# A change to a kernel

A Trainium2 kernel in raw Bass. Each change is traced through the code before it is run; then its result is given, and at the end why.

## The inputs

From the reference program:

~~~python
D_MODEL = 1024
BATCH = 1
SEQ = 1024
DEPTH = 1
CHUNK = 64
HEAD_DIM = 64
N_HEADS_A = 8
N_KV_A = 2
GROUP_A = N_HEADS_A // N_KV_A
N_HEADS_B = 8
WIDTH_A = N_HEADS_A * HEAD_DIM
KV_WIDTH_A = N_KV_A * HEAD_DIM
WIDTH_B = N_HEADS_B * HEAD_DIM
MIX_WIDTH = WIDTH_A + WIDTH_B
WINDOW = 128
WIN_CHUNKS = WINDOW // CHUNK
BAND = WIN_CHUNKS * CHUNK
NUM_BUCKETS = 32
MAX_DISTANCE = 128
Q_BLOCK = 128
EPS = 1e-6
NEG_INF = -1e30
IN_SIZES = (WIDTH_A, KV_WIDTH_A, KV_WIDTH_A, WIDTH_A, WIDTH_B, WIDTH_B, WIDTH_B, WIDTH_B, N_HEADS_B)
IN_WIDTH = sum(IN_SIZES)
SPLITS = tuple(int(v) for v in np.cumsum(IN_SIZES)[:-1])
kernel_name = "hymba_swa_sinks_fox_gated_hybrid"
_drawn_inputs = setup_inputs
def setup_inputs(seed: int = 0) -> dict:
    key = jax.random.key(seed)
    ks = jax.random.split(key, 12)
    f32 = jnp.float32
    x = jax.random.normal(ks[0], (BATCH, SEQ, D_MODEL), f32)
    norm_gain = 1.0 + 0.05 * jax.random.normal(ks[1], (DEPTH, D_MODEL), f32)
    w_in = jax.random.normal(ks[2], (DEPTH, D_MODEL, IN_WIDTH), f32) * D_MODEL ** -0.5
    b_forget = 1.0 + 0.1 * jax.random.normal(ks[3], (DEPTH, N_HEADS_B), f32)
    q_norm_a = 1.0 + 0.05 * jax.random.normal(ks[4], (DEPTH, HEAD_DIM), f32)
    k_norm_a = 1.0 + 0.05 * jax.random.normal(ks[5], (DEPTH, HEAD_DIM), f32)
    q_norm_b = 1.0 + 0.05 * jax.random.normal(ks[6], (DEPTH, HEAD_DIM), f32)
    k_norm_b = 1.0 + 0.05 * jax.random.normal(ks[7], (DEPTH, HEAD_DIM), f32)
    sinks = 0.5 * jax.random.normal(ks[8], (DEPTH, N_HEADS_A), f32)
    rel_bias_table = 0.5 * jax.random.normal(ks[9], (NUM_BUCKETS, N_HEADS_A), f32)
    w_out = jax.random.normal(ks[10], (DEPTH, MIX_WIDTH, D_MODEL), f32) * MIX_WIDTH ** -0.5
    return {"x": x, "norm_gain": norm_gain, "w_in": w_in, "b_forget": b_forget,
            "q_norm_a": q_norm_a, "k_norm_a": k_norm_a, "q_norm_b": q_norm_b, "k_norm_b": k_norm_b,
            "sinks": sinks, "rel_bias_table": rel_bias_table, "w_out": w_out}
def setup_inputs(seed=0):
    import zlib
    import numpy as np
    out = dict(_drawn_inputs(seed))
    spreads = {}
    factors = {'b_forget': 4.281,
     'q_norm_a': 8.0,
     'k_norm_a': 8.0,
     'q_norm_b': 6.853,
     'k_norm_b': 7.403,
     'sinks': 8.0,
     'rel_bias_table': 2.797}
    for name, (base, spread) in spreads.items():
        noise = np.random.default_rng([zlib.crc32(name.encode()), seed]).standard_normal(out[name].shape)
        drawn = base * np.exp(spread * noise) if base else spread * noise
        out[name] = __import__('jax').numpy.asarray(drawn.astype(out[name].dtype))
    for name, factor in factors.items():
        out[name] = (out[name] * factor).astype(out[name].dtype)
    return out
~~~

## The kernel

This version passes the check below. Parts that the changes do not touch are left out, as marked.

~~~python
from contextlib import ExitStack
import numpy as np
import concourse.bass as bass
from concourse import mybir
F32 = mybir.dt.float32
F32R = mybir.dt.float32r
BF16 = mybir.dt.bfloat16
ALU = mybir.AluOpType
ACT = mybir.ActivationFunctionType
AX = mybir.AxisListType
P = 128
SEQ = 1024
DM = 1024
HD = 64
NH = 8
WID = NH * HD
NT = SEQ // P
NK = DM // P
NP = NH // 2
PAIR = 2 * HD
CHUNK = 64
KEYS_A = 192
BUCKETS = 32
TOEP = 320
EPS = 1e-6
BIG = 1e30
KV = 2 * 2 * HD
QA, KA, GA, QB, KB, VB, GB, FB = 0, 512, 768, 1280, 1792, 2304, 2816, 3328
CHUNKS = [QA, QB, KB, VB, GA, GB]
BANKS = 4
TILE_B = [7, 1, 5, 3, 6, 0, 4, 2]
LAG = 2
def hybrid_layer(nc, x, norm_gain, w_in, b_forget, q_norm_a, k_norm_a, q_norm_b, k_norm_b,
                 sinks, rel_table, w_out, one_hot, toep_dram, c_dram, out):
    with ExitStack() as ctx:
        at = [16512]
        def place(name, shape, dt, offset=None):
            size = int(np.prod(shape[1:])) * (2 if dt == BF16 else 4)
            o = at[0] if offset is None else offset
            if offset is None:
                at[0] += (size + 31) // 32 * 32
            return nc.alloc_sbuf_tensor_at(name, shape, dt, offset=o)
        def region(size):
            o = at[0]
            at[0] += size
            return o
        def sem(name):
            return ctx.enter_context(nc.semaphore(name))
# ... lines 49 to 52 left out
        r_vb = region(16384)
        r_ka = region(8192)
        r_vabias = region(4096 + 6176)
        r_work = region(12288)
# ... lines 57 to 64 left out
        v_a = place("v_a", [P, NT, PAIR], F32, r_vabias)
# ... lines 66 to 72 left out
        fe = place("fe", [NH, SEQ], F32, r_qk + 16384 + 4096)
        f_ones = place("f_ones", [NH, SEQ], F32, r_qk + 16384 + 8192)
        c_row = place("c_row", [NH, SEQ], F32, r_qk + 16384 + 12288)
        sq = place("sq", [P, 2, 512], F32, r_work)
        qn = place("qn", [P, 4, 512], F32, r_work + 4096)
        ge = place("ge", [P, 2, 512], F32, r_work)
        gate_b = place("gate_b", [P, NT, 1024], F32, r_hhi)
        stq_a = place("stq_a", [P, SEQ], F32, r_vb)
        stk_a = place("stk_a", [P, SEQ], F32, r_vb + 4096)
        prob_a = place("prob_a", [P, 4, 256], F32, r_vb + 8192)
        pT_a = place("pT_a", [P, 2, 256], F32, r_vb + 12288)
        stb_a = place("stb_a", [P, 2, KEYS_A + 1], F32, r_vb + 14336)
        hT_spare = place("hT_spare", [P, NT, 2, 512], F32, r_hhi)
        q_raw = hT_spare[:, 0:2, 1, :]
        q_hl0 = place("q_hl0", [P, 2, 512], F32R, r_raw)
        k_hi0 = place("k_hi0", [P, 2, 512], F32R, r_raw + 4096)
        k_lo0 = place("k_lo0", [P, 2, 512], F32R, r_vabias + 4096)
        k_raw0 = place("k_raw0", [P, 2, 512], F32, r_vabias + 4096)
        hT_spare_r = place("hT_spare_r", [P, NT, 2, 512], F32R, r_hhi)
        q_hl = [q_hl0[:, :, :], hT_spare_r[:, 2:4, 1, :]]
        k_hi = [k_hi0[:, :, :], hT_spare_r[:, 4:6, 1, :]]
        k_lo = [k_lo0[:, :, :], hT_spare_r[:, 6:8, 1, :]]
        k_raw = [k_raw0[:, :, :], hT_spare[:, 6:8, 1, :]]
# ... lines 96 to 115 left out
        def columns(n):
            cols[0] += n
            return small[:, cols[0] - n:cols[0]]
# ... lines 119 to 126 left out
        ps = nc.alloc_psum_tensor("ps", [P, 8, 512], F32)
        def prob_b(u):
            n = (TILE_B[u % 8] + 1) * P
            return (prob_big if u % 2 == 0 else prob_small)[:, (u // 2) % 2, 0:n]
        def scores_b(u):
            b = 0 if u % 2 == 0 else 2 + (u // 2) % 2
            return ps[:, b:b + 2 - u % 2, :].rearrange("p b s -> p (b s)")
        def slot_b(u):
            return 8 * ((u // 8) % 2) + TILE_B[u % 8]
        def is_last(p):
            return isinstance(p, int) and p == NP
        s_x = [sem(f"x_in{i}") for i in range(4)]
# ... lines 139 to 143 left out
        s_ck, s_wo = sem("c_keys_in"), sem("wo_in")
# ... lines 145 to 150 left out
        s_proj, s_evac = sem("projected"), sem("projection_read")
        s_sq, s_ss, s_rt, s_rs = sem("squared"), sem("squares_summed"), sem("root_set"), sem("rstd_set")
        s_T, s_Te = sem("qk_turned"), sem("qk_stored")
        s_gsc = sem("gains_scaled")
        s_f, s_fT, s_fa, s_fd = sem("f_tok_set"), sem("f_turned"), sem("f_act"), sem("f_dve")
        s_tb, s_tbe, s_fl, s_fle, s_bias = (sem("toep_row_made"), sem("toep_row_set"), sem("bias_flipped"),
                                            sem("bias_read"), sem("bias_masked"))
        s_ge, s_gd = sem("gate_exp"), sem("gate_chain")
        s_padz = sem("prob_pad_zero")
        s_st = [sem("head0_staged"), sem("head1_staged")]
        s_qkhi, s_qklo = sem("q_k_hi_set"), sem("q_k_lo_set")
        s_S, s_L, s_E = sem("scores_made"), sem("scores_biased"), sem("exponentials_set")
        s_PT0, s_PT1 = sem("probs_turned0"), sem("probs_turned1")
        s_pa, s_pd = sem("probs_T_by_act"), sem("probs_T_by_dve")
        s_O, s_y = sem("pv_made"), sem("y_written")
        s_ee, s_dt, s_rd = sem("sink_exp"), sem("denominator_set"), sem("denominator_inverted")
        s_yo, s_ga = sem("y_unscaled"), sem("y_a_gated")
        s_wohi, s_wolo = sem("wo_hi_set"), sem("wo_lo_set")
        s_yT, s_yhi, s_ylo = sem("y_turned"), sem("yT_hi_set"), sem("yT_lo_set")
        s_op, s_osb = sem("out_made"), sem("out_added")
        block = ctx.enter_context(nc.Block())
        def f32(ap):
            return ap.bitcast(F32)
        def chunk_cols(n):
            return CHUNKS[n - 1]
        @block.sync
        def _(sp):
            def load_x(t):
                if t >= 4:
                    sp.wait_ge(s_xT, 2 * (t - 4) + 2)
                sp.dma_start(xs[:, t % 4, :], x[t * P:(t + 1) * P, :]).then_inc(s_x[t % 4], 16)
            def load_w(n, half):
                if n >= 1:
                    sp.wait_ge(s_wlo, NK * (n - 1) + 4 * half + 4)
                c = chunk_cols(n)
                sp.dma_start(w_raw[:, 4 * half:4 * half + 4, :],
                             w_in[512 * half:512 * half + 512, c:c + 512].rearrange("(k p) c -> p k c", p=P)
                             ).then_inc(s_w[half], 16)
            load_x(0)
            sp.dma_start(gain_row[:, :], norm_gain.partition_broadcast(P)).then_inc(s_gain, 16)
            for half in range(2):
                rows = w_in[512 * half:512 * half + 512, :]
                sp.dma_start(w_raw[:, 4 * half:4 * half + 4, 0:KV],
                             rows[:, KA:KA + KV].rearrange("(k p) c -> p k c", p=P)).then_inc(s_w[half], 16)
                sp.dma_start(w_raw[:, 4 * half:4 * half + 4, KV:KV + NH],
                             rows[:, FB:FB + NH].rearrange("(k p) c -> p k c", p=P)).then_inc(s_w[half], 16)
            for t in range(1, NT):
                load_x(t)
# ... lines 199 to 207 left out
            def head_rows(r):
                return slice(r * HD, (r + 1) * HD)
            def stage_a(p, r):
                rows = head_rows(r)
                for dst, src in ((stq_a[rows, :], qkT[rows, 0, bass.ds(p, 1), :]),
                                 (stk_a[rows, :], kTa[rows, bass.ds(p // 2, 1), :]),
                                 (stb_a[:, r, :], bias_a[:, bass.ds(p * 2 + r, 1), :])):
                    sp.dma_start(dst, src.rearrange("p a s -> p (a s)")).then_inc(s_st[r], 16)
            def stage_b(p, r):
                for half in range(2):
                    for dst, which in ((k_raw[r], 2), (q_raw, 1)):
                        src = qkT[head_rows(r), which, bass.ds(p, 1), :].rearrange("p a (c s) -> p (a c) s", c=2)
                        sp.dma_start(dst[head_rows(half), :, :], src).then_inc(s_st[r], 16)
                sp.dma_start(c_keys[:, r:r + 1, :], c_dram[bass.ds(p * 2 + r, 1), :].partition_broadcast(P)
                             ).then_inc(s_st[r], 16)
            def load_wo(k):
                sp.dma_start(wo_raw[:, :], w_out[bass.ds(k * P, P), :]).then_inc(s_wo, 16)
            for n in range(2, 4):
                load_w(n, 0)
# ... lines 227 to 234 left out
            with sp.Fori(1, NP) as p:
                for r in range(2):
                    sp.wait_ge(s_L, p * 16 + (8 * r - 8))
                    stage_a(p, r)
            load_w(6, 0)
            load_w(6, 1)
            sp.wait_ge(s_cw, 16)
            sp.wait_ge(s_wlo, 7 * NK)
            sp.wait_ge(s_proj, 6 * NT + 2)
            stage_b(0, 0)
            load_wo(0)
            sp.wait_ge(s_proj, 7 * NT)
            sp.wait_ge(s_qklo, 2)
            stage_b(0, 1)
            with sp.Fori(1, NP) as p:
                sp.wait_ge(s_L, p * 16 + 56)
                stage_b(p, 0)
                sp.wait_ge(s_wolo, p * 2 - 1)
                load_wo(p * 2 - 1)
                sp.wait_ge(s_L, p * 16 + 64)
                stage_b(p, 1)
                sp.wait_ge(s_wolo, p * 2)
                load_wo(p * 2)
            sp.wait_ge(s_wolo, NK - 1)
            load_wo(NK - 1)
            for t in range(NT):
                if t == 0:
                    for r in range(2):
                        sp.wait_ge(s_st[r], (48 + 80) * NP)
                if t >= 2:
                    sp.wait_ge(s_osb, 2 * (t - 2) + 2)
# ... lines 266 to 269 left out
            sp.wait_ge(s_osb, 2 * NT)
            sp.dma_start(out[(NT - 1) * P:, :], o_sb[:, (NT - 1) % 2, :]).then_inc(s_o[(NT - 1) % 2], 16)
            sp.wait_ge(s_o[0], 16 * NT // 2)
            sp.wait_ge(s_o[1], 16 * NT // 2)
        @block.gpsimd
        def _(pool):
            nc.gpsimd.memset(ident[:, :], 0.0).then_inc(s_zero, 1)
            nc.gpsimd.memset(flip[:, :], 0.0).then_inc(s_zero, 1)
            nc.gpsimd.memset(mask_h[:, :], 0.0).then_inc(s_zero, 1)
            nc.gpsimd.memset(prob_a[:, :, 0:CHUNK], 0.0).then_inc(s_padz, 1)
            pool.wait_ge(s_zero, 3)
            nc.gpsimd.affine_select(out=ident[:, :], in_=ident[:, :], compare_op=ALU.not_equal, fill=1.0,
                                    base=0, pattern=[[-1, P]], channel_multiplier=1).then_inc(s_cst, 1)
            nc.gpsimd.affine_select(out=flip[:, :], in_=flip[:, :], compare_op=ALU.not_equal, fill=1.0,
                                    base=-(P - 1), pattern=[[1, P]], channel_multiplier=1).then_inc(s_cst, 1)
            nc.gpsimd.affine_select(out=mask_h[:, :], in_=mask_h[:, :], compare_op=ALU.is_ge, fill=BIG,
                                    base=0, pattern=[[-1, P]], channel_multiplier=1).then_inc(s_cst, 1)
            pool.wait_ge(s_cst, 3)
            nc.gpsimd.tensor_copy(ident_h[:, :], ident[:, :]).then_inc(s_cst, 1)
            parts = pool.alloc_register("wo_parts")
            pool.reg_mov(parts, 16)
            pool.wait_ge(s_proj, 7 * NT)
            with pool.Fori(0, NK) as k:
                hi, lo = (w[:, bass.ds(k, 1), :].rearrange("p a c -> p (a c)") for w in (wo_hi, wo_lo))
                pool.wait_ge(s_wo, parts)
                pool.reg_add(parts, parts, 16)
                nc.gpsimd.tensor_copy(hi, wo_raw[:, :]).then_inc(s_wohi, 1)
                pool.wait_ge(s_wohi, k + 1)
                nc.gpsimd.tensor_tensor(lo, wo_raw[:, :], f32(hi), ALU.subtract).then_inc(s_wolo, 1)
        @block.scalar
        def _(act):
            for dst, src in ((g_raw[:, 0:1], q_norm_a), (g_raw[:, 1:2], q_norm_b), (g_raw[:, 2:3], k_norm_b),
                             (g_raw[:, 3:4], k_norm_a)):
                for half in range(2):
                    act.dma_start(dst[half * HD:(half + 1) * HD, :], src.rearrange("a d -> d a")).then_inc(s_small, 16)
            act.dma_start(sink[:, :], sinks.partition_broadcast(P)).then_inc(s_small, 16)
            act.dma_start(bf[:, :], b_forget.partition_broadcast(P)).then_inc(s_small, 16)
            act.dma_start(table[:, :], rel_table).then_inc(s_hot, 16)
            act.dma_start(hot[:, :], one_hot).then_inc(s_hot, 16)
            def split_hi(n, cols, ks):
                for k in ks:
                    if isinstance(n, int) and n == 0:
                        act.wait_ge(s_w[k // 4], 32)
                    else:
                        act.wait_ge(s_w[k // 4], n * 16 + 32)
                        if k < NK - 1:
                            act.wait_ge(s_wused, n * (NK - 1) + (k - NK + 2))
                        else:
                            act.wait_ge(s_proj, n * NT)
                    nc.scalar.copy(w_hi[:, k, 0:cols], w_raw[:, k, 0:cols]).then_inc(s_whi, 1)
            def square_x(t):
                act.wait_ge(s_x[t % 4], 16 * (t // 4 + 1))
                nc.scalar.activation(x_sq[:, :], xs[:, t % 4, :], ACT.Square,
                                     accum_out=x_ss[:, t:t + 1]).then_inc(s_xsq, 1)
                act.wait_ge(s_xsq, t + 1)
                if t == 0:
                    act.wait_ge(s_gsc, 1)
                nc.scalar.activation(x_rt[:, t:t + 1], x_ss[:, t:t + 1], ACT.Sqrt, scale=1.0 / DM,
                                     bias=eps_t[:, 0:1]).then_inc(s_xrt, 1)
            def hT_high(t):
                for b in range(2):
                    act.wait_ge(s_xT, 2 * t + b + 1)
                    nc.scalar.copy(hT_hi[:, t, 4 * b:4 * b + 4, :],
                                   ps[:, 6 + b, :].rearrange("p (k c) -> p k c", k=4)).then_inc(s_hhi, 1)
            def norm_roots(j, t, groups):
                act.wait_ge(s_proj, j + 1)
                if not (isinstance(j, int) and j < 2):
                    act.wait_ge(s_ss, j - 1)
                nc.scalar.activation(sq[:, t % 2, 0:groups * HD], ps[:, t % BANKS, 0:groups * HD],
                                     ACT.Square).then_inc(s_sq, 1)
                act.wait_ge(s_ss, j + 1)
                nc.scalar.activation(rt[:, t % 2, 0:groups], ss[:, t % 2, 0:groups], ACT.Sqrt, scale=1.0 / HD,
                                     bias=eps_t[:, 0:1]).then_inc(s_rt, 1)
            def store_ka(j):
                act.wait_ge(s_T, j + 1)
                nc.scalar.activation(kTa[:, :, j * P:(j + 1) * P],
                                     ps[:, 4 + j % 2, 0:2 * P].rearrange("p (g c) -> p g c", g=2),
                                     ACT.Copy, scale=g_sc[:, 3:4]).then_inc(s_Te, 1)
            def store_qk(which, j, t):
                act.wait_ge(s_T, j + 1)
                nc.scalar.activation(qkT[:, bass.ds(which, 1), :, t * P:(t + 1) * P].rearrange("p a b c -> p (a b) c"),
                                     ps[:, 4 + t % 2, :].rearrange("p (g c) -> p g c", g=NP),
                                     ACT.Copy, scale=g_sc[:, bass.ds(which, 1)]).then_inc(s_Te, 1)
# ... lines 353 to 401 left out
            def exp_scores(p, u, base, pr, slot):
                act.wait_ge(s_L, p * 16 + (base + u + 1))
                nc.scalar.activation(pr, pr, ACT.Exp, scale=-1.0, bias=mx[:, slot:slot + 1],
                                     accum_out=den[:, slot:slot + 1]).then_inc(s_E, 1)
            def exp_sink(p, g):
                nc.scalar.activation(es[:, 4 * g:4 * g + 4], mx[:, 4 * g:4 * g + 4], ACT.Exp,
                                     bias=sink[:, bass.ds(p * 2 + g // 2, 1)]).then_inc(s_ee, 1)
            def store_probs_a(p, u, first):
                act.wait_ge(s_PT0, p * 8 + (u // 2 + 1))
                if not (first and u < 2):
                    act.wait_ge(s_O, p * 16 + (u - 1))
                o = 0 if u % 8 else P
                nc.scalar.copy(pT_a[:, 0, o:256], ps[:, 4, o:256]).then_inc(s_pa, 1)
            def attend_a(p, first):
                for s in range(16):
                    if s % 2 == 0 and not (first and s < 2):
                        store_probs_a(p, s - 2, first)
                    c0 = 0 if s % 8 else CHUNK
                    exp_scores(p, s, 0, prob_a[:, s % 4, CHUNK + c0:256], s)
                    if s % 4 == 0 and s > 0:
                        exp_sink(p, s // 4 - 1)
                    if s == 0 and not first:
                        exp_sink(p - 1, 3)
            attend_a(0, True)
            with act.Fori(1, NP) as p:
                attend_a(p, False)
            store_probs_a(NP, -2, False)
            exp_sink(NP - 1, 3)
            def split_high(p, r, part):
                act.wait_ge(s_st[r], p * 80 + (48 * NP + 80))
                nc.scalar.copy((k_hi, q_hl)[part][r], (k_raw[r], q_raw)[part]).then_inc(s_qkhi, 1)
            split_hi(5, 512, range(NK))
            for t in range(2 * NT):
                if t == NT - 1:
                    split_hi(6, 512, [NK - 1])
                act.wait_ge(s_proj, 5 * NT + t + 1)
                if t >= 2:
                    act.wait_ge(s_evac, 5 * NT + t - 1)
                nc.scalar.activation(ge[:, t % 2, :], ps[:, t % BANKS, :], ACT.Sigmoid).then_inc(s_ge, 1)
                if t == NT + 5:
# ... lines 442 to 445 left out
            def store_probs_b(p, u):
                nb = min(4, TILE_B[u % 8] + 1)
                act.wait_ge(s_PT0, p * 16 + (32 + u + 1))
                act.wait_ge(s_O, p * 16 + (64 + u - 1))
                nc.scalar.copy(pT_b[:, u % 2, 0:nb, :],
                               ps[:, 4, 0:nb * P].rearrange("p (k c) -> p k c", k=nb)).then_inc(s_pa, 1)
            def attend_b(p, units):
                for u in units:
                    if not (u in (0, 1) and isinstance(p, int)):
                        store_probs_b(p, u - 2)
                    exp_scores(p, u, 64, prob_b(u), slot_b(u))
                    if u % 8 in (4, 5) and not is_last(p):
                        split_high(p, 0 if u < 0 else 1, u % 2)
# ... lines 459 to 472 left out
        def _(dve):
            nc.vector.memset(eps_t[:, :], EPS).then_inc(s_gsc, 1)
            def scale_gains():
                dve.wait_ge(s_small, 160)
                nc.vector.tensor_scalar(g_sc[:, 0:2], g_raw[:, 0:2], -(HD ** -0.5), None, ALU.mult)
                nc.vector.tensor_copy(g_sc[:, 2:4], g_raw[:, 2:4])
                nc.vector.tensor_scalar(bias_a[:, :, KEYS_A], sink[:, :], -1.0, None, ALU.mult).then_inc(s_gsc, 1)
            def split_lo(n, cols, ks):
                for k in ks:
                    dve.wait_ge(s_whi, n * NK + (k + 1))
                    nc.vector.tensor_tensor(w_lo[:, k, 0:cols], w_raw[:, k, 0:cols], f32(w_hi[:, k, 0:cols]),
                                            ALU.subtract).then_inc(s_wlo, 1)
            def norm_x(t):
                dve.wait_ge(s_xrt, t + 1)
                nc.vector.reciprocal(x_rs[:, t:t + 1], x_rt[:, t:t + 1]).then_inc(s_xrs, 1)
                dve.wait_ge(s_xrs, t + 1)
                if t == 0:
                    dve.wait_ge(s_gain, 16)
                nc.vector.scalar_tensor_tensor(out=xs[:, t % 4, :], in0=xs[:, t % 4, :], scalar=x_rs[:, t:t + 1],
                                               in1=gain_row[:, :], op0=ALU.mult, op1=ALU.mult).then_inc(s_xn, 1)
            def hT_low(t):
                for b in range(2):
                    dve.wait_ge(s_hhi, 2 * t + b + 1)
                    nc.vector.tensor_tensor(hT_lo[:, t, 4 * b:4 * b + 4, :],
                                            ps[:, 6 + b, :].rearrange("p (k c) -> p k c", k=4),
                                            f32(hT_hi[:, t, 4 * b:4 * b + 4, :]), ALU.subtract).then_inc(s_hlo, 1)
            def rstd(j, t, groups):
                dve.wait_ge(s_sq, j + 1)
                nc.vector.tensor_reduce(ss[:, t % 2, 0:groups],
                                        sq[:, t % 2, 0:groups * HD].rearrange("p (g d) -> p g d", d=HD),
                                        AX.X, ALU.add).then_inc(s_ss, 1)
                dve.wait_ge(s_rt, j + 1)
                nc.vector.reciprocal(rs[:, t % 2, 0:groups], rt[:, t % 2, 0:groups]).then_inc(s_rs, 1)
                dve.wait_ge(s_rs, j + 1)
            def scaled(j, t):
                rstd(j, t, NH)
                dve.wait_ge(s_T, j - 3)
                nc.vector.tensor_tensor(qn[:, t % 4, :].rearrange("p (g d) -> p g d", d=HD),
                                        ps[:, t % BANKS, :].rearrange("p (g d) -> p g d", d=HD),
                                        rs[:, t % 2, :].unsqueeze(2).to_broadcast([P, NH, HD]),
                                        ALU.mult).then_inc(s_evac, 1)
# ... lines 514 to 544 left out
            for t in range(NT):
# ... lines 546 to 550 left out
                if t == 1:
                    for half in range(2):
                        dve.wait_ge(s_fT, half + 1)
                        last = nc.vector.tensor_copy(fz[:, half * 512:half * 512 + 512], ps[0:NH, 6 + half, :])
                    last.then_inc(s_fd, 1)
# ... lines 556 to 559 left out
                if t == 4:
                    dve.wait_ge(s_fa, 2)
                    nc.vector.scalar_tensor_tensor(out=fz[:, :], in0=fz[:, :], scalar=0.0, in1=fe[:, :],
                                                   op0=ALU.min, op1=ALU.subtract).then_inc(s_fd, 1)
                    dve.wait_ge(s_fd, 3)
                    nc.vector.tensor_tensor_scan(c_row[:, :], f_ones[:, :], fz[:, :], 0.0,
# ... lines 566 to 572 left out
                if t == 5:
                    dve.wait_ge(s_fle, 4)
                    nc.vector.memset(bias_a[0:CHUNK, :, 2 * CHUNK:3 * CHUNK], BIG).then_inc(s_bias, 1)
                    nc.vector.memset(bias_a[CHUNK:P, :, 0:CHUNK], BIG).then_inc(s_bias, 1)
            with dve.Fori(2, 4) as n:
                for t in range(NT):
# ... lines 579 to 581 left out
                    if t == NT - 2:
                        split_lo(n + 1, 512, range(NK - 1))
            dve.wait_ge(s_padz, 1)
            scored = dve.alloc_register("scored")
            dve.reg_mov(scored, 1)
            def next_scores():
                dve.wait_ge(s_S, scored)
                dve.reg_add(scored, scored, 1)
            def head_of(which, p, r):
                return (qkT[:, which, bass.ds(p, 1), :].rearrange("p a s -> p (a s)")
                        .rearrange("p (t c) -> p t c", c=PAIR)[:, :, r * HD:(r + 1) * HD])
            def finish_a(p, g):
                c = slice(4 * g, 4 * g + 4)
                dve.wait_ge(s_ee, p * 4 + (g + 1))
                nc.vector.tensor_tensor(dt_[:, c], den[:, c], es[:, c], ALU.add).then_inc(s_dt, 1)
                dve.wait_ge(s_dt, p * 4 + (g + 1))
                nc.vector.reciprocal(rd[:, c], dt_[:, c]).then_inc(s_rd, 1)
                dve.wait_ge(s_rd, p * 4 + (g + 1))
                if g == 0:
                    dve.wait_ge(s_st[1], p * 48 + 48)
                dve.wait_ge(s_O, p * 16 + (4 * g + 4))
                o = ps[:, 6 + g % 2, :].rearrange("p (t c) -> p t c", t=4)[:, :, bass.ds((p // 2) * HD, HD)]
                nc.vector.tensor_tensor(head_of(0, p, g // 2)[:, 4 * (g % 2):4 * (g % 2) + 4, :], o,
                                        rd[:, c].unsqueeze(2).to_broadcast([P, 4, HD]), ALU.mult).then_inc(s_y, 1)
            def attend_a(p, first):
                for s in range(16):
                    if s % 4 == 3 and not (first and s < 7):
                        finish_a(p if s >= 7 else p - 1, (s // 4 - 1) % 4)
                    r, c0 = s // 8, 0 if s % 8 else CHUNK
                    if s % 8 == 0:
                        dve.wait_ge(s_st[r], p * 48 + 48)
                    if not (first and s < 4):
                        dve.wait_ge(s_PT0 if s % 2 == 0 else s_PT1, p * 8 + ((s - 4) // 2 + 1))
                    next_scores()
                    nc.vector.tensor_tensor_reduce(
                        prob_a[:, s % 4, CHUNK + c0:256], ps[:, s % 4, c0:KEYS_A], stb_a[:, r, c0:KEYS_A],
                        1.0, stb_a[:, r, KEYS_A:KEYS_A + 1], ALU.add, ALU.min, mx[:, s:s + 1]).then_inc(s_L, 1)
                    if s % 2 == 1 and not (first and s < 2):
                        store_probs_a(p, s - 2, first)
            def store_probs_a(p, u, first):
                dve.wait_ge(s_PT1, p * 8 + (u // 2 + 1))
                if not (first and u < 2):
                    dve.wait_ge(s_O, p * 16 + (u - 1))
                nc.vector.tensor_copy(pT_a[:, 1, :], ps[:, 5, 0:256]).then_inc(s_pd, 1)
            attend_a(0, True)
            with dve.Fori(1, NP) as p:
                attend_a(p, False)
            store_probs_a(NP, -1, False)
            finish_a(NP - 1, 3)
            def split_low(p, r, part):
                dve.wait_ge(s_qkhi, p * 4 + (2 * r + part + 1))
                rows = slice(0, P) if part == 0 else slice(HD, P)
                hi, raw = ((k_hi, q_hl)[part][r][rows, :, :], (k_raw[r], q_raw)[part][rows, :, :])
                lo = k_lo[r] if part == 0 else hi
                nc.vector.tensor_tensor(lo, raw, f32(hi), ALU.subtract).then_inc(s_qklo, 1)
            for t in range(NT):
                if t == NT - 1:
                    split_lo(5, 512, [NK - 1])
                dve.wait_ge(s_proj, 4 * NT + t + 1)
                nc.vector.tensor_copy(v_b[:, t, :], ps[:, t % BANKS, :]).then_inc(s_evac, 1)
                if t == NT - 2:
                    split_lo(5, 512, range(NK - 1))
            for t in range(2 * NT):
                e = ge[:, t % 2, :]
# ... lines 646 to 663 left out
            def finish_b(p, g):
                pair, r, odd = p if g >= 0 else p - 1, (g // 2) % 2, 1 - g % 2
                def own(tiles):
                    return tiles.rearrange("p (t o) d -> p t o d", o=2)[:, :, odd, :]
                dve.wait_ge(s_O, p * 16 + (64 + 4 * g + 4))
                d, q = (a[:, 8 * r:8 * r + 8].rearrange("p (t o) -> p t o", o=2)[:, :, odd] for a in (den, rd))
                nc.vector.reciprocal(q, d).then_inc(s_rd, 1)
                dve.wait_ge(s_rd, p * 4 + (4 * NP + g + 1))
                o = ps[:, 6 + g % 2, :].rearrange("p (t c) -> p t c", t=4)[:, :, r * HD:(r + 1) * HD]
                y = own(head_of(1, pair, r))
                nc.vector.tensor_tensor(y, o, q.unsqueeze(2).to_broadcast([P, 4, HD]), ALU.mult).then_inc(s_yo, 1)
                dve.wait_ge(s_yo, p * 4 + (g + 1))
                gate = own(gate_b[:, :, bass.ds(pair * PAIR + r * HD, HD)])
                nc.vector.tensor_tensor(y, y, gate, ALU.mult).then_inc(s_y, 1)
            def store_probs_b(p, u):
                nb = TILE_B[u % 8] - 3
                dve.wait_ge(s_PT1, p * 8 + (32 + u // 2 + 1))
                dve.wait_ge(s_O, p * 16 + (64 + u - 1))
                nc.vector.tensor_copy(pT_b[:, u % 2, 4:4 + nb, :],
                                      ps[:, 5, 0:nb * P].rearrange("p (k c) -> p k c", k=nb)).then_inc(s_pd, 1)
            def attend_b(p, units):
                for u in units:
                    lead = isinstance(p, int) and u >= 0
                    if u % 4 == 3 and not (lead and u < 7):
                        finish_b(p, (u - 7) // 4)
                    r, n = (u // 8) % 2, (TILE_B[u % 8] + 1) * P
                    if not (lead and u < 4):
                        dve.wait_ge(s_PT0, p * 16 + (32 + u - 3))
                        if u % 2 == 0:
                            dve.wait_ge(s_PT1, p * 8 + (32 + u // 2 - 1))
                    next_scores()
                    nc.vector.tensor_tensor_reduce(
                        prob_b(u), scores_b(u)[:, 0:n], c_keys[:, r, 0:n], 1.0, 3e38, ALU.add, ALU.min,
                        mx[:, slot_b(u):slot_b(u) + 1]).then_inc(s_L, 1)
                    if u % 2 == 0 and not (lead and u < 2):
                        store_probs_b(p, u - 2)
                    if u % 8 in (4, 5) and not is_last(p):
                        split_low(p, 0 if u < 0 else 1, u % 2)
            dve.wait_ge(s_evac, 7 * NT)
            attend_b(0, range(8))
            with dve.Fori(1, NP) as p:
                attend_b(p, range(-8, 8))
            attend_b(NP, range(-8, 0))
            store_probs_b(NP, -2)
            finish_b(NP, -1)
            for t in range(NT + 1):
                if t < NT:
                    for b in range(2):
                        dve.wait_ge(s_yhi, 2 * t + b + 1)
                        nc.vector.tensor_tensor(yT_lo[:, t % 2, 4 * b:4 * b + 4, :],
                                                ps[:, 4 + b, :].rearrange("p (k c) -> p k c", k=4),
                                                f32(yT_hi[:, t % 2, 4 * b:4 * b + 4, :]), ALU.subtract).then_inc(s_ylo, 1)
                if t >= 1:
                    r = t - 1
# ... lines 718 to 725 left out
        def _(pe):
            def turn(dst, src):
                return nc.tensor.transpose(dst, src, ident[:, :])
            def turn_x(t):
                pe.wait_ge(s_xn, t + 1)
                if t == 0:
                    pe.wait_ge(s_cst, 4)
                for b in range(2):
                    if t >= 1:
                        pe.wait_ge(s_hlo, 2 * (t - 1) + b + 1)
                    for k in range(4):
                        last = turn(ps[:, 6 + b, k * P:(k + 1) * P], xs[:, t % 4, (4 * b + k) * P:(4 * b + k + 1) * P])
                    last.then_inc(s_xT, 1)
            def project(n, t, j, cols, first):
                if not (first and t < BANKS):
                    pe.wait_ge(s_evac, j - BANKS + 1)
                for k in range(NK):
                    if t == 0:
                        pe.wait_ge(s_whi, n * NK + k + 1)
                        pe.wait_ge(s_wlo, n * NK + k + 1)
                    for i, (h, w) in enumerate(((hT_hi, w_hi), (hT_hi, w_lo), (hT_lo, w_hi))):
                        mm = nc.tensor.matmul(ps[:, t % BANKS, 0:cols], h[:, t, k, :], w[:, k, 0:cols],
                                              start=(k == 0 and i == 0), stop=(k == NK - 1 and i == 2))
                    if t == NT - 1 and k < NK - 1:
                        mm.then_inc(s_wused, 1)
                mm.then_inc(s_proj, 1)
            def turn_qk(j, t, blocks, early=False):
                pe.wait_ge(s_evac, j + 1)
                if not early:
                    pe.wait_ge(s_Te, j - 1)
                for g in range(blocks):
                    last = turn(ps[:, 4 + t % 2, g * P:(g + 1) * P], qn[:, t % 4, g * P:(g + 1) * P])
                last.then_inc(s_T, 1)
            for s in range(NT + 1):
                if s < NT:
                    turn_x(s)
                if s == 3:
                    pe.wait_ge(s_hot, 32)
                    pe.wait_ge(s_hlo, 8)
                    nc.tensor.matmul(ps[0:NH, 7, 0:TOEP], table[:, :], hot[:, :], start=True, stop=True).then_inc(s_tb, 1)
                    pe.wait_ge(s_tbe, 1)
                if s >= 1:
# ... lines 768 to 772 left out
            for t in range(NT):
# ... lines 774 to 785 left out
                if t in (3, 5):
# ... lines 787 to 789 left out
                    for i in range(t - 3, t - 1):
                        if t == 5:
                            pe.wait_ge(s_fle, i - 1)
                        nc.tensor.matmul(ps[:, 6 + i % 2, 0:2 * KEYS_A], flip[:, :],
                                         toep[:, 2 * i:2 * i + 2, :].rearrange("p h s -> p (h s)"),
                                         start=True, stop=True).then_inc(s_fl, 1)
            with pe.Fori(2, 4) as n:
                for t in range(NT):
                    j = n * NT + t
                    project(n, t, j, 512, False)
                    turn_qk(j - LAG, (t - LAG) % NT, NP)
            def scores_a(p, u, first):
                r, t = u // 8, u % 8
                k0, c0 = (t * P - CHUNK, 0) if t else (0, CHUNK)
                if t == 0:
                    pe.wait_ge(s_st[r], p * 48 + 48)
                if first and u < 4:
                    pe.wait_ge(s_evac, 3 * NT + 5 + u)
                else:
                    pe.wait_ge(s_L, p * 16 + (u - 3))
                nc.tensor.matmul(ps[:, u % 4, c0:KEYS_A], stq_a[r * HD:(r + 1) * HD, t * P:(t + 1) * P],
                                 stk_a[r * HD:(r + 1) * HD, k0:(t + 1) * P],
                                 start=True, stop=True).then_inc(s_S, 1)
            def turn_probs_a(p, u, first):
                pe.wait_ge(s_E, p * 16 + (u + 1))
                if first and u < 2:
                    pe.wait_ge(s_Te, 4 * NT - 1 + u)
                else:
                    pe.wait_ge(s_pa if u % 2 == 0 else s_pd, p * 8 + u // 2)
                for b in range(0 if u % 8 else 1, 2):
                    last = turn(ps[:, 4 + u % 2, b * P:(b + 1) * P], prob_a[:, u % 4, b * P:(b + 1) * P])
                last.then_inc(s_PT0 if u % 2 == 0 else s_PT1, 1)
            def weigh_a(p, u, first):
                t = u % 8
                pe.wait_ge(s_pa if u % 2 == 0 else s_pd, p * 8 + (u // 2 + 1))
                g = (u // 4) % 4
                if u % 4 == 0 and not (first and u < 8):
                    pe.wait_ge(s_y, p * 4 + (u // 4 - 1))
                for b in range(0 if t else 1, 2):
                    last = nc.tensor.matmul(ps[:, 6 + g % 2, (u % 4) * PAIR:(u % 4 + 1) * PAIR],
                                            pT_a[:, u % 2, b * P:(b + 1) * P], v_a[:, t - 1 + b, :],
                                            start=(b == 0 or t == 0), stop=(b == 1))
                last.then_inc(s_O, 1)
            def attend_a(p, first):
                for s in range(16):
                    scores_a(p, s, first)
                    if first and s < 2:
                        turn_qk(4 * NT - 2 + s, NT - 2 + s, NP)
                    else:
                        turn_probs_a(p, s - 2, first)
                    if not (first and s < 3):
                        weigh_a(p, s - 3, first)
            attend_a(0, True)
            with pe.Fori(1, NP) as p:
                attend_a(p, False)
            turn_probs_a(NP, -2, False)
            weigh_a(NP, -3, False)
            turn_probs_a(NP, -1, False)
            weigh_a(NP, -2, False)
            weigh_a(NP, -1, False)
            with pe.Fori(4, 7) as n:
                for t in range(NT):
                    project(n, t, n * NT + t, 512, False)
            def scores_b_made(p, u, lead):
                r, i = (u // 8) % 2, TILE_B[u % 8]
                if u % 8 == 0:
                    pe.wait_ge(s_qklo, p * 4 + (2 * (u // 8) + 2))
                if lead and u in (0, 1, 3):
                    pe.wait_ge(s_evac, 7 * NT - 2 + (u + 1) // 2)
                else:
                    pe.wait_ge(s_L, p * 16 + (64 + u - (1 if u % 2 == 0 else 3)))
                q = q_hl[r][:, i // 4, (i % 4) * P:(i % 4 + 1) * P]
                n, banks = (i + 1) * P, scores_b(u)
                for c in range(0, n, 512):
                    w = min(512, n - c)
                    for k in (k_hi, k_lo):
                        nc.tensor.matmul(banks[:, c:c + w], q, k[r][:, c // 512, 0:w],
                                         start=(k is k_hi), stop=(k is k_lo))
                nc.tensor.matmul(banks[:, i * P:n], ident_h[:, :], mask_h[:, :],
                                 start=False, stop=True, skip_group_check=True).then_inc(s_S, 1)
            def turn_probs_b(p, u):
                nb = TILE_B[u % 8] + 1
                pe.wait_ge(s_E, p * 16 + (64 + u + 1))
                pe.wait_ge(s_pa, p * 16 + (32 + u))
                for k in range(min(4, nb)):
                    last = turn(ps[:, 4, k * P:(k + 1) * P], prob_b(u)[:, k * P:(k + 1) * P])
                last.then_inc(s_PT0, 1)
                if nb > 4:
                    pe.wait_ge(s_pd, p * 8 + (32 + u // 2))
                    for k in range(4, nb):
                        last = turn(ps[:, 5, (k - 4) * P:(k - 3) * P], prob_b(u)[:, k * P:(k + 1) * P])
                    last.then_inc(s_PT1, 1)
            def weigh_b(p, u):
                i = TILE_B[u % 8]
                pe.wait_ge(s_pa, p * 16 + (32 + u + 1))
                if i > 3:
                    pe.wait_ge(s_pd, p * 8 + (32 + u // 2 + 1))
                if u % 4 == 0:
                    pe.wait_ge(s_y, p * 4 + (4 * NP + u // 4 - 1))
                pair = p if u >= 0 else p - 1
                o = ps[:, 6 + (u // 4) % 2, (i // 2) * PAIR:(i // 2 + 1) * PAIR]
                for k in range(i + 1):
                    last = nc.tensor.matmul(o, pT_b[:, u % 2, k, :], v_b[:, k, bass.ds(pair * PAIR, PAIR)],
                                            start=(k == 0), stop=(k == i))
                last.then_inc(s_O, 1)
            def attend_b(p, units):
                for u in units:
                    lead = isinstance(p, int) and u >= 0
                    scores_b_made(p, u, lead)
                    if not (lead and u < 2):
                        turn_probs_b(p, u - 2)
                    if not (lead and u < 3):
                        weigh_b(p, u - 3)
# ... lines 903 to 911 left out
            def turn_y(t):
                for b in range(2):
                    if t >= 1:
                        pe.wait_ge(s_ylo, 2 * (t - 1) + b + 1)
                    for k in range(4):
                        last = turn(ps[:, 4 + b, k * P:(k + 1) * P], qkT[:, b, k, t * P:(t + 1) * P])
                    last.then_inc(s_yT, 1)
# ... lines 919 to 936 left out
def bucket_one_hot():
    rel = np.arange(TOEP) - (KEYS_A - 1)
    half, exact = BUCKETS // 2, BUCKETS // 4
    n = np.abs(rel)
    f = np.float32
    large = exact + (np.log(np.maximum(n, 1).astype(f) / f(exact)) / f(np.log(16.0)) * f(half - exact)).astype(np.int32)
    bucket = np.where(rel > 0, half, 0) + np.where(n < exact, n, np.minimum(large, half - 1))
    return (bucket[None, :] == np.arange(BUCKETS)[:, None]).astype(np.float32)
def kernel(**inputs):
# ... lines 946 to 954 left out
    args = [nc.dram_tensor(n, a.shape, F32, kind="ExternalInput").ap() for n, a in arrays.items()]
    toep_dram = nc.dram_tensor("toep_rows", (NH, TOEP), F32).ap()
    c_dram = nc.dram_tensor("c_rows", (NH, SEQ), F32).ap()
    out = nc.dram_tensor("out_0_dram", (SEQ, DM), F32, kind="ExternalOutput").ap()
# ... lines 959 to 962 left out
~~~

## The check

Each version is built for the chip and then run in the instruction-level simulator with its race detector on. The run must end, and the outputs must be finite and agree with the reference within bounds. A version can fail by a data race, a semaphore race, a deadlock, NaN or inf, wrong values, a read of memory that it has not written, or a refusal by the build. The simulator fills memory that was never written with NaN and refuses most reads of bytes that still belong to an earlier tile.

## Change 1, to the kernel above

~~~diff
--- before.py
+++ after.py
@@ -79,9 +79,9 @@
         gate_b = place("gate_b", [P, NT, 1024], F32, r_hhi)
         stq_a = place("stq_a", [P, SEQ], F32, r_vb)
         stk_a = place("stk_a", [P, SEQ], F32, r_vb + 4096)
-        prob_a = place("prob_a", [P, 4, 256], F32, r_vb + 8192)
-        pT_a = place("pT_a", [P, 2, 256], F32, r_vb + 12288)
-        stb_a = place("stb_a", [P, 2, KEYS_A + 1], F32, r_vb + 14336)
+        prob_a = place("prob_a", [P, 4, 256], F32, r_work)
+        pT_a = place("pT_a", [P, 4, 256], F32, r_vb + 8192)
+        stb_a = place("stb_a", [P, 2, KEYS_A + 1], F32, r_vb + 12288)
         hT_spare = place("hT_spare", [P, NT, 2, 512], F32, r_hhi)
         q_raw = hT_spare[:, 0:2, 1, :]
         q_hl0 = place("q_hl0", [P, 2, 512], F32R, r_raw)
@@ -158,7 +158,7 @@
         s_ge, s_gd = sem("gate_exp"), sem("gate_chain")
         s_padz = sem("prob_pad_zero")
         s_st = [sem("head0_staged"), sem("head1_staged")]
-        s_qkhi, s_qklo = sem("q_k_hi_set"), sem("q_k_lo_set")
+        s_khi, s_klo, s_qhi, s_qlo = sem("k_hi_set"), sem("k_lo_set"), sem("q_hi_set"), sem("q_lo_set")
         s_S, s_L, s_E = sem("scores_made"), sem("scores_biased"), sem("exponentials_set")
         s_PT0, s_PT1 = sem("probs_turned0"), sem("probs_turned1")
         s_pa, s_pd = sem("probs_T_by_act"), sem("probs_T_by_dve")
@@ -244,14 +244,14 @@
             stage_b(0, 0)
             load_wo(0)
             sp.wait_ge(s_proj, 7 * NT)
-            sp.wait_ge(s_qklo, 2)
+            sp.wait_ge(s_qlo, 1)
             stage_b(0, 1)
             with sp.Fori(1, NP) as p:
-                sp.wait_ge(s_L, p * 16 + 56)
+                sp.wait_ge(s_L, p * 16 + 57)
                 stage_b(p, 0)
                 sp.wait_ge(s_wolo, p * 2 - 1)
                 load_wo(p * 2 - 1)
-                sp.wait_ge(s_L, p * 16 + 64)
+                sp.wait_ge(s_L, p * 16 + 65)
                 stage_b(p, 1)
                 sp.wait_ge(s_wolo, p * 2)
                 load_wo(p * 2)
@@ -276,7 +276,6 @@
             nc.gpsimd.memset(ident[:, :], 0.0).then_inc(s_zero, 1)
             nc.gpsimd.memset(flip[:, :], 0.0).then_inc(s_zero, 1)
             nc.gpsimd.memset(mask_h[:, :], 0.0).then_inc(s_zero, 1)
-            nc.gpsimd.memset(prob_a[:, :, 0:CHUNK], 0.0).then_inc(s_padz, 1)
             pool.wait_ge(s_zero, 3)
             nc.gpsimd.affine_select(out=ident[:, :], in_=ident[:, :], compare_op=ALU.not_equal, fill=1.0,
                                     base=0, pattern=[[-1, P]], channel_multiplier=1).then_inc(s_cst, 1)
@@ -286,16 +285,40 @@
                                     base=0, pattern=[[-1, P]], channel_multiplier=1).then_inc(s_cst, 1)
             pool.wait_ge(s_cst, 3)
             nc.gpsimd.tensor_copy(ident_h[:, :], ident[:, :]).then_inc(s_cst, 1)
-            parts = pool.alloc_register("wo_parts")
-            pool.reg_mov(parts, 16)
-            pool.wait_ge(s_proj, 7 * NT)
-            with pool.Fori(0, NK) as k:
+            pool.wait_ge(s_ss, 4 * NT)
+            nc.gpsimd.memset(prob_a[:, :, 0:CHUNK], 0.0).then_inc(s_padz, 1)
+            parts, staged0, staged1, q_his, q_los = (pool.alloc_register(n) for n in ("wo_parts", "staged0", "staged1", "q_his", "q_los"))
+            for q, first in ((parts, 32), (staged0, 48 * NP + 160), (staged1, 48 * NP + 160), (q_his, 3), (q_los, 3)):
+                pool.reg_mov(q, first)
+            def wait_next(semaphore, q, step, known):
+                if known is None:
+                    pool.wait_ge(semaphore, q)
+                    pool.reg_add(q, q, step)
+                else:
+                    pool.wait_ge(semaphore, known)
+            def split_q(r, known=True):
+                wait_next(s_st[r], (staged0, staged1)[r], 80, 48 * NP + 80 if known else None)
+                nc.gpsimd.tensor_copy(q_hl[r], q_raw).then_inc(s_qhi, 1)
+                wait_next(s_qhi, q_his, 1, r + 1 if known else None)
+                low = q_hl[r][HD:P, :, :]
+                nc.gpsimd.tensor_tensor(low, q_raw[HD:P, :, :], f32(low), ALU.subtract).then_inc(s_qlo, 1)
+                wait_next(s_qlo, q_los, 1, r + 1 if known else None)
+            def split_wo(k):
                 hi, lo = (w[:, bass.ds(k, 1), :].rearrange("p a c -> p (a c)") for w in (wo_hi, wo_lo))
-                pool.wait_ge(s_wo, parts)
-                pool.reg_add(parts, parts, 16)
+                wait_next(s_wo, parts, 16, 16 * (k + 1) if isinstance(k, int) else None)
                 nc.gpsimd.tensor_copy(hi, wo_raw[:, :]).then_inc(s_wohi, 1)
                 pool.wait_ge(s_wohi, k + 1)
                 nc.gpsimd.tensor_tensor(lo, wo_raw[:, :], f32(hi), ALU.subtract).then_inc(s_wolo, 1)
+            split_q(0)
+            pool.wait_ge(s_proj, 7 * NT)
+            split_q(1)
+            split_wo(0)
+            with pool.Fori(1, NP) as p:
+                split_q(0, False)
+                split_wo(p * 2 - 1)
+                split_q(1, False)
+                split_wo(p * 2)
+            split_wo(NK - 1)
         @block.scalar
         def _(act):
             for dst, src in ((g_raw[:, 0:1], q_norm_a), (g_raw[:, 1:2], q_norm_b), (g_raw[:, 2:3], k_norm_b),
@@ -408,10 +431,10 @@
                                      bias=sink[:, bass.ds(p * 2 + g // 2, 1)]).then_inc(s_ee, 1)
             def store_probs_a(p, u, first):
                 act.wait_ge(s_PT0, p * 8 + (u // 2 + 1))
-                if not (first and u < 2):
-                    act.wait_ge(s_O, p * 16 + (u - 1))
+                if not (first and u < 4):
+                    act.wait_ge(s_O, p * 16 + (u - 3))
                 o = 0 if u % 8 else P
-                nc.scalar.copy(pT_a[:, 0, o:256], ps[:, 4, o:256]).then_inc(s_pa, 1)
+                nc.scalar.copy(pT_a[:, u % 4, o:256], ps[:, 4, o:256]).then_inc(s_pa, 1)
             def attend_a(p, first):
                 for s in range(16):
                     if s % 2 == 0 and not (first and s < 2):
@@ -427,9 +450,9 @@
                 attend_a(p, False)
             store_probs_a(NP, -2, False)
             exp_sink(NP - 1, 3)
-            def split_high(p, r, part):
+            def split_high(p, r, half):
                 act.wait_ge(s_st[r], p * 80 + (48 * NP + 80))
-                nc.scalar.copy((k_hi, q_hl)[part][r], (k_raw[r], q_raw)[part]).then_inc(s_qkhi, 1)
+                nc.scalar.copy(k_hi[r][:, half, :], k_raw[r][:, half, :]).then_inc(s_khi, 1)
             split_hi(5, 512, range(NK))
             for t in range(2 * NT):
                 if t == NT - 1:
@@ -605,8 +628,8 @@
                                         rd[:, c].unsqueeze(2).to_broadcast([P, 4, HD]), ALU.mult).then_inc(s_y, 1)
             def attend_a(p, first):
                 for s in range(16):
-                    if s % 4 == 3 and not (first and s < 7):
-                        finish_a(p if s >= 7 else p - 1, (s // 4 - 1) % 4)
+                    if s % 4 == 0 and not (first and s < 8):
+                        finish_a(p if s >= 8 else p - 1, (s // 4 - 2) % 4)
                     r, c0 = s // 8, 0 if s % 8 else CHUNK
                     if s % 8 == 0:
                         dve.wait_ge(s_st[r], p * 48 + 48)
@@ -620,20 +643,19 @@
                         store_probs_a(p, s - 2, first)
             def store_probs_a(p, u, first):
                 dve.wait_ge(s_PT1, p * 8 + (u // 2 + 1))
-                if not (first and u < 2):
-                    dve.wait_ge(s_O, p * 16 + (u - 1))
-                nc.vector.tensor_copy(pT_a[:, 1, :], ps[:, 5, 0:256]).then_inc(s_pd, 1)
+                if not (first and u < 4):
+                    dve.wait_ge(s_O, p * 16 + (u - 3))
+                nc.vector.tensor_copy(pT_a[:, u % 4, :], ps[:, 5, 0:256]).then_inc(s_pd, 1)
             attend_a(0, True)
             with dve.Fori(1, NP) as p:
                 attend_a(p, False)
+            finish_a(NP - 1, 2)
             store_probs_a(NP, -1, False)
             finish_a(NP - 1, 3)
-            def split_low(p, r, part):
-                dve.wait_ge(s_qkhi, p * 4 + (2 * r + part + 1))
-                rows = slice(0, P) if part == 0 else slice(HD, P)
-                hi, raw = ((k_hi, q_hl)[part][r][rows, :, :], (k_raw[r], q_raw)[part][rows, :, :])
-                lo = k_lo[r] if part == 0 else hi
-                nc.vector.tensor_tensor(lo, raw, f32(hi), ALU.subtract).then_inc(s_qklo, 1)
+            def split_low(p, r, half):
+                dve.wait_ge(s_khi, p * 4 + (2 * r + half + 1))
+                nc.vector.tensor_tensor(k_lo[r][:, half, :], k_raw[r][:, half, :], f32(k_hi[r][:, half, :]),
+                                        ALU.subtract).then_inc(s_klo, 1)
             for t in range(NT):
                 if t == NT - 1:
                     split_lo(5, 512, [NK - 1])
@@ -697,8 +719,8 @@
                         mx[:, slot_b(u):slot_b(u) + 1]).then_inc(s_L, 1)
                     if u % 2 == 0 and not (lead and u < 2):
                         store_probs_b(p, u - 2)
-                    if u % 8 in (4, 5) and not is_last(p):
-                        split_low(p, 0 if u < 0 else 1, u % 2)
+                    if u % 8 in (5, 6) and not is_last(p):
+                        split_low(p, 0 if u < 0 else 1, (u + 1) % 2)
             dve.wait_ge(s_evac, 7 * NT)
             attend_b(0, range(8))
             with dve.Fori(1, NP) as p:
@@ -827,7 +849,7 @@
                     pe.wait_ge(s_y, p * 4 + (u // 4 - 1))
                 for b in range(0 if t else 1, 2):
                     last = nc.tensor.matmul(ps[:, 6 + g % 2, (u % 4) * PAIR:(u % 4 + 1) * PAIR],
-                                            pT_a[:, u % 2, b * P:(b + 1) * P], v_a[:, t - 1 + b, :],
+                                            pT_a[:, u % 4, b * P:(b + 1) * P], v_a[:, t - 1 + b, :],
                                             start=(b == 0 or t == 0), stop=(b == 1))
                 last.then_inc(s_O, 1)
             def attend_a(p, first):
@@ -837,23 +859,24 @@
                         turn_qk(4 * NT - 2 + s, NT - 2 + s, NP)
                     else:
                         turn_probs_a(p, s - 2, first)
-                    if not (first and s < 3):
-                        weigh_a(p, s - 3, first)
+                    if not (first and s < 4):
+                        weigh_a(p, s - 4, first)
             attend_a(0, True)
             with pe.Fori(1, NP) as p:
                 attend_a(p, False)
-            turn_probs_a(NP, -2, False)
-            weigh_a(NP, -3, False)
-            turn_probs_a(NP, -1, False)
-            weigh_a(NP, -2, False)
-            weigh_a(NP, -1, False)
+            for u in (-2, -1):
+                turn_probs_a(NP, u, False)
+                weigh_a(NP, u - 2, False)
+            for u in (-2, -1):
+                weigh_a(NP, u, False)
             with pe.Fori(4, 7) as n:
                 for t in range(NT):
                     project(n, t, n * NT + t, 512, False)
             def scores_b_made(p, u, lead):
                 r, i = (u // 8) % 2, TILE_B[u % 8]
                 if u % 8 == 0:
-                    pe.wait_ge(s_qklo, p * 4 + (2 * (u // 8) + 2))
+                    pe.wait_ge(s_qlo, p * 2 + (u // 8 + 1))
+                    pe.wait_ge(s_klo, p * 4 + (2 * (u // 8) + 2))
                 if lead and u in (0, 1, 3):
                     pe.wait_ge(s_evac, 7 * NT - 2 + (u + 1) // 2)
                 else:
~~~

### Trace

1. Hunks, in order.
 - `prob_a` moves to `r_work`; `pT_a` gets 4 slots at `r_vb + 8192`; `stb_a` moves to `r_vb + 12288`.
 - `s_qkhi, s_qklo` become `s_khi, s_klo, s_qhi, s_qlo`.
 - The sync queue waits on `s_qlo` 1 and on `s_L` `p*16+57` and `p*16+65`.
 - The Pool pad memset moves behind `s_ss`; Pool gains `split_q` and five registers; `split_wo` is partly peeled.
 - ACT: `store_probs_a` uses slot `u % 4` and `s_O` `u-3`; `split_high` works on halves of k.
 - DVE: `finish_a` runs at s%4==0; its store uses 4 slots; there is an extra tail `finish_a(NP - 1, 2)`; `split_low` works on k halves at u%8 in (5,6).
 - PE: `weigh_a` lags by 4 with slot `u % 4`; the tail is reordered; `scores_b_made` waits on `s_qlo` and `s_klo`.

2. Bytes. `prob_a` is 4*256*4 = 4096 at `r_work`, exactly over `sq` and `ge` (4096 each); `qn` starts at +4096. `pT_a` covers `r_vb` 8192..12288 and `stb_a` takes 2*193*4 = 1544, ending at 13832 of 16384. `stq_a` and `stk_a` end at 8192. No overlap inside the phase.

3. Does the pad memset race with `sq`? `s_ss` rises once per normalised tile, and `rstd(j, ...)` waits through j+1. Chunks 0..3 give j = 0..31, so `pool.wait_ge(s_ss, 4 * NT)` needs 32, the reduction that reads the last `sq`. The DVE wait on `s_padz` comes after that tile and before attention, so the producer is not blocked by its consumer. `chunk0_tile` is partly unseen, but `act.wait_ge(s_ss, j + 1)` fixes the numbering.

4. Does `ge` overwrite live `prob_a`? The first Sigmoid waits `s_proj` 41, a matmul after all PE turns of attention A. The Trainium skill's TensorE page says matmuls start and complete in program order, so every transpose read of `prob_a` is over. DVE's writes precede those reads through `s_L` and `s_E`. Closed.

5. `v_b` covers `pT_a` with tiles 4 and 5, and `stb_a` with tile 6. Tile 4 waits `s_proj` 37, after all `weigh_a`; the `stb_a` readers are earlier DVE instructions, and PE's turns waited for their `s_L`. Earlier tenants of `r_vb` and the first staging wait sit partly in left-out lines; no printed line shows a conflict.

6. `pT_a` reuse. Store u overwrites slot u%4, last read by weigh u-4. The wait `p*16 + (u - 3)` counts weighs 0..u-4: u=4 at p=0 needs 1; u=15 at p=3 needs 60. The guard `first and u < 4` skips only first uses. With u%8==0 columns 0:128 are unwritten, but `weigh_a` then starts at b=1, and slot 0 at u=4 is fully rewritten (o=0). No stale or unwritten read.

7. Does the later weigh deadlock against `finish_a`? DVE g order: s=8 gives 0, s=12 gives 1, s=0 gives (0-2)%4 = 2 of p-1, s=4 gives 3 of p-1.
 - p=0, s=8: `s_O` 4 needs weigh 3 at PE s=7. That needs scores 7 (`s_L` 4), turn 5 (`s_E` 6) and `s_pd` 2 from store 3 at DVE s=5. All precede. `s_ee` 1 needs exp 4, so `s_L` 5; DVE has issued 8.
 - p=0, s=12: `s_O` 8 needs weigh 7 at PE s=11 and store 7 at DVE s=9.
 - p=1, s=0: `s_O` 12 needs weigh 11 at PE s=15, whose turn 13 needs `s_E` 14 and `s_pd` 6 (store 11, DVE s=13). Met.
 - p=1, s=4: `s_O` 16 needs weigh -1 at PE s=3 and store -1 at DVE s=1. `s_ee` 4 comes after exp 16. Met.

8. Banks 6/7. weigh 8 waits `s_y` 1 (g=0 read at DVE s=8, PE s=12). weigh -4 at p=1 waits `s_y` 2, weigh 0 at p=1 waits 3, weigh 4 waits 4. Each is the finish that read the same bank, so no PE write meets a DVE read there.

9. Late statistics. At p=1, slots 8..11 of `den` are read by g=2 at DVE s=0, and rewritten by exp 8 only after `s_L` 25. Slots 12..15 are read at s=4; `mx` 12..15 is rewritten at s=12, after `s_ee` 4 was awaited. Closed.

10. Tail. PE turn -2, weigh -4 (`s_y` 14, available), turn -1 (`s_pd` 31, store -3 at DVE s=15), weigh -3, then -2 (`s_pa` 32) and -1 (`s_pd` 32). DVE's `finish_a(NP - 1, 2)` needs `s_O` 60, which weigh 11 of p=3 gives inside the loop; then store -1 needs `s_PT1` 32. No cycle.

11. `q_raw` is single. `stage_b(0, 1)` waits `s_qlo` 1, which follows both Pool reads. For p=1, `s_L` 73 = 64+9 means unit 8 of pair 0 is scored; its PE scores waited `s_qlo` 2, so the second q split is over. `s_L` 81 means unit 0 of pair 1, whose scores waited `s_qlo` 3. The old 56 and 64 would not have covered this; the +1 does.

12. Other buffers: at 73 all head 0 scores, hence `q_hl[0]`, `k_hi[0]`, `k_lo[0]` and `c_keys` row 0, are consumed; at 81 head 1 likewise. `split_q(0)` first writes `r_raw` before `s_proj` 56, but its `s_st[0]` 272 follows sync's `s_wlo` 7*NK, the last reader of `w_raw` there. `split_q(1)` has `s_proj` 56 of its own.

13. Pool counts. First waits are 272 and 1, 2; registers start at 352, 3, 3, and `parts` at 32 for k=1. Over p=1..3, staging reaches 512 = 128*NP, q counts reach 8, k=7 awaits 128. Pool-to-Pool dependencies have `s_qhi`/`s_qlo` waits, as the Trainium skill's GPSIMD page demands. Operands are SBUF only, start at the same partition 64, and a same-type copy and subtract already serve `wo`.

14. k halves. DVE at u=-3, u=-2 gives half 0, 1; ACT at -4, -3 gives 0, 1, one unit ahead. PE waits `s_klo`: u=0 at p gives 4p+2, u=-8 gives 4p, ending at 16. The first pair's head 0 calls are in left-out lines; both helpers keep three positional arguments. Any left-out use of the old names would break the build, but none is printed.

15. Sync and Pool interlock. p=1: stage 0, `s_wolo` 1, load 1, `s_L` 81, stage 1, `s_wolo` 2, load 2; Pool takes q0, wo 1, q1, wo 2 in that order. `s_L` 81 needs only q0 and k 0. ACT's wait at u=4 needs stage 1, released by unit 0. The last `s_wolo` 7 precedes load 7. No cycle.

16. Weighing: no fault found. The riskiest new access is the staging write over `q_raw` while Pool may still read it; `sp.wait_ge(s_L, p * 16 + 57)` with `pe.wait_ge(s_qlo, p * 2 + (u // 8 + 1))` closes it. The remaining risk is an unseen tenant of the moved buffers. A pass is forecast.

Verdict before the run: it passes the check (chance of passing: 85 in 100).

### Result

The version passed the check.

## Why change 1 passed

A near version failed with a data race:

~~~text
RaceCondition: Serialization hazard (Pool instruction with Q7 core 0 reading SBUF partitions 64-79 then Pool instruction with Q7 core 4 reading SBUF partitions 64-79): the earlier instruction is Pool instruction #17 and engine Pool is only synchronized with Pool instructions through #16 when the current instruction issues; two Q7 cores both reading, or both writing, the same 16 SBUF partitions at the same time can corrupt data and hang the Pool engine (seen on trn2 hardware). Make the Pool engine wait for the earlier instruction's completion before it issues the current one.
Earlier instruction:
[cut]
~~~

From that version to this one (the hunks that bear on the fault; one other is left out):

~~~diff
--- before.py
+++ after.py
@@ -288,22 +288,23 @@
             pool.wait_ge(s_ss, 4 * NT)
             nc.gpsimd.memset(prob_a[:, :, 0:CHUNK], 0.0).then_inc(s_padz, 1)
-            parts, rows_used, heads = (pool.alloc_register(n) for n in ("wo_parts", "staged", "heads"))
-            for q, first in ((parts, 16), (rows_used, 48 * NP + 80), (heads, 1)):
+            parts, staged0, staged1, q_his, q_los = (pool.alloc_register(n) for n in ("wo_parts", "staged0", "staged1", "q_his", "q_los"))
+            for q, first in ((parts, 32), (staged0, 48 * NP + 160), (staged1, 48 * NP + 160), (q_his, 3), (q_los, 3)):
                 pool.reg_mov(q, first)
-            def split_q(r):
-                pool.wait_ge(s_st[r], rows_used)
-                if r == 1:
-                    pool.reg_add(rows_used, rows_used, 80)
+            def wait_next(semaphore, q, step, known):
+                if known is None:
+                    pool.wait_ge(semaphore, q)
+                    pool.reg_add(q, q, step)
                 else:
-                    pool.reg_add(rows_used, rows_used, 0)
+                    pool.wait_ge(semaphore, known)
+            def split_q(r, known=True):
+                wait_next(s_st[r], (staged0, staged1)[r], 80, 48 * NP + 80 if known else None)
                 nc.gpsimd.tensor_copy(q_hl[r], q_raw).then_inc(s_qhi, 1)
-                pool.wait_ge(s_qhi, heads)
-                pool.reg_add(heads, heads, 1)
+                wait_next(s_qhi, q_his, 1, r + 1 if known else None)
                 low = q_hl[r][HD:P, :, :]
                 nc.gpsimd.tensor_tensor(low, q_raw[HD:P, :, :], f32(low), ALU.subtract).then_inc(s_qlo, 1)
+                wait_next(s_qlo, q_los, 1, r + 1 if known else None)
             def split_wo(k):
                 hi, lo = (w[:, bass.ds(k, 1), :].rearrange("p a c -> p (a c)") for w in (wo_hi, wo_lo))
-                pool.wait_ge(s_wo, parts)
-                pool.reg_add(parts, parts, 16)
+                wait_next(s_wo, parts, 16, 16 * (k + 1) if isinstance(k, int) else None)
                 nc.gpsimd.tensor_copy(hi, wo_raw[:, :]).then_inc(s_wohi, 1)
                 pool.wait_ge(s_wohi, k + 1)
~~~

The easiest place to break is the new Pool sequence. `split_q` ends with a subtract on `q_raw[HD:P, :, :]`, which starts at partition 64. The following Pool copy, `tensor_copy(hi, wo_raw[:, :])` or the copy of `q_raw`, starts at partition 0. Cores are counted from each operand's start partition, so core 0 of the subtract and core 4 of the copy both read partitions 64-79.

The message states the deciding rule: two Q7 cores must not both read, or both write, the same 16 partitions at once. The skill page states that consecutive Pool instructions are no barrier, but warns only of stale reads.

The passing code closes it with `wait_next(s_qlo, q_los, 1, r + 1 if known else None)` after the subtract. The near version lacked that wait, and its message names cores 0 and 4 on 64-79.

The pair is likely the subtract of `split_q(1)` and the copy of `split_wo(0)`. After `split_q(0)`, `split_q(1)` is already ordered through `sp.wait_ge(s_qlo, 1)` and the staging semaphore, while `s_wo` orders nothing after the second subtract. The passing registers also fit: `q_los` starts at 3 after two peeled heads, and its last wait asks for 8.

On a chip. No chip run of this version is shown, and a pass in the simulator leaves that open.

The trace in hindsight. The forecast was right. Step 13 decided it: it names the `s_qlo` wait, but for a wrong reason. "Pool-to-Pool dependencies have `s_qhi`/`s_qlo` waits" is false for `s_qlo`: the next copy uses nothing that the subtract wrote. That wait separates two reads of partitions 64-79 by different cores, which the trace never considered; noting that operands "start at the same partition 64" within one instruction did not test the next instruction's start at 0. The `s_qhi` half is right, and the recounted 272, 352, 512, 8 and 128 hold. Step 1 miscounts slightly: `parts` was there before, so Pool gains four registers, not five. Steps 3, 5 and 14 leaned on left-out lines (`chunk0_tile`, earlier tenants of `r_vb`, the first pair's head 0 split calls); the pass settles those doubts for the simulator.

To carry over. When Pool work on a partition slice starting at 64 is placed before Pool work starting at 0, map each instruction's cores from its own start partition and check for a completion wait between them, even where they share no data dependency.
